# A change to a kernel

A Trainium2 kernel in raw Bass. Each change is traced through the code before it is run; then its result is given, and at the end why.

## The inputs

From the reference program:

~~~python
D_MODEL = 1024
BATCH = 1
SEQ = 512
DEPTH = 1
DEC_BATCH = 8
DEC_SEQ = 8
PAST_LEN = 4096
PAGE_SIZE = 128
MIX_WIDTH = D_MODEL
SB_HEAD_DIM = 64
SB_WIDTH = MIX_WIDTH // 2
SB_HEADS = SB_WIDTH // SB_HEAD_DIM
SB_SCALE = SB_HEAD_DIM ** -0.5
SB_BIAS_INIT = -7.0
CONV_CH = MIX_WIDTH - SB_WIDTH
CONV_GROUP_DIM = 64
CONV_GROUPS = CONV_CH // CONV_GROUP_DIM
CONV_K = 3
IN_WIDTH = 3 * SB_WIDTH + 3 * CONV_CH
N_MEM = 256
CA_HEADS = 4
CA_HEAD_DIM = 128
CA_WIDTH = CA_HEADS * CA_HEAD_DIM
CA_SCALE = CA_HEAD_DIM ** -0.5
D_FF = ((8 * D_MODEL // 3 + 255) // 256) * 256
BLOCK_Q = 128
EPS = 1e-6
kernel_name = "hymba_stickbreak_shortconv_decode_step"
~~~

The reference program's inputs, by name, type and shape:

~~~text
x_prompt: float32 [1, 512, 1024]
x_sample: float32 [8, 8, 1024]
mem_prompt: float32 [1, 256, 1024]
cache_sb_k: float32 [1, 320, 128, 8, 64]
cache_sb_v: float32 [1, 320, 128, 8, 64]
cache_mem_k: float32 [1, 8, 256, 4, 128]
cache_mem_v: float32 [1, 8, 256, 4, 128]
state_conv: float32 [1, 8, 2, 512]
page_table: int32 [8, 32]
g_mix: float32 [1, 1024]
w_in: float32 [1, 1024, 3072]
sb_bias: float32 [1, 8]
w_conv: float32 [1, 3, 512]
g_attn_out: float32 [1, 512]
g_conv_out: float32 [1, 512]
w_out: float32 [1, 1024, 1024]
g_mem: float32 [1, 1024]
g_ca: float32 [1, 1024]
w_cq: float32 [1, 1024, 512]
w_ck: float32 [1, 1024, 512]
w_cv: float32 [1, 1024, 512]
w_co: float32 [1, 512, 1024]
g_ffn: float32 [1, 1024]
w_gate: float32 [1, 1024, 2816]
w_up: float32 [1, 1024, 2816]
w_down: float32 [1, 2816, 1024]
g_final: float32 [1024]
~~~

## The kernel

This version passes the check below. Parts that the changes do not touch are left out, as marked.

~~~python
from contextlib import ExitStack
import numpy as np
import concourse.bass as bass
from concourse import mybir
F32 = mybir.dt.float32
F32R = mybir.dt.float32r
I32 = mybir.dt.int32
ALU = mybir.AluOpType
ACT = mybir.ActivationFunctionType
AX = mybir.AxisListType
P = 128
D = 1024
KD = D // P
SEQ = 512
# ... lines 15 to 17 left out
T = SEQ + NS
HALF = T // 2
HEADS, HD = 8, 64
HP = HEADS * HD // P
CH = 512
KC = CH // P
PAGES = 32
NMEM = 256
MT = NMEM // P
CAH = 4
# ... lines 28 to 32 left out
SLOTW = 256
# ... lines 34 to 36 left out
def hybrid_layer(nc, x_p, x_s, mem, ck, cv, cmk, cmv, st_conv, ptab, g_mix, w_in, sb_bias, w_conv,
# ... lines 38 to 41 left out
    with ctx:
# ... lines 43 to 51 left out
        def at(name, shape, off, dt=F32):
            return nc.alloc_sbuf_tensor_at(name, [P] + shape, dt, offset=off)
        def sem(name):
            return ctx.enter_context(nc.semaphore(name))
        R_X, R_H, R_P = region(KD * T * 4), region(2 * KD * T * 4), region(24 * T * 4)
        R_W, R_M, R_K = region(6 * 8192), region(16384), region(8192)
        R_V, R_C, R_R = region(14336), region(4096), region(2304 + 1024 + 1024 + 320)
# ... lines 59 to 61 left out
        pT = at("pT", [24, T], R_P)
        w_raw = [at(f"w_raw{i}", [8, SLOTW], R_W + i * 8192) for i in range(2)]
        w_hi = [at(f"w_hi{i}", [8, SLOTW], R_W + (4 - 2 * i) * 8192, F32R) for i in range(2)]
# ... lines 65 to 68 left out
        cs = at("cs", [KC, 18], R_R + 4352)
        x_sq = at("x_sq", [D], R_P)
        x_dg = at("x_dg", [5, P], R_P + 4096)
        x_tok = at("x_tok", [5, D], R_P + 18432)
        mT = at("mT", [KD, NMEM], R_K)
        m_dg = at("m_dg", [MT, P], R_P + 6656)
        m_tok = at("m_tok", [MT, D], R_V)
        st_rows = at("st_rows", [CH], R_V + 8192)
        vec_rows = at("vec_rows", [P], R_V + 10240)
        m_hi = at("m_hi", [KD, NMEM], R_M, F32R)
        m_lo = at("m_lo", [KD, NMEM], R_M + 8192, F32R)
        mkT = at("mkT", [CAH, NMEM], R_K)
        mv_tok = at("mv_tok", [MT, CH], R_K + 4096)
        v_tok = at("v_tok", [5, CH], R_V)
        mvT = at("mvT", [CAH, NMEM], R_V + 10240)
        k_rows = at("k_rows", [5, CH], R_H + 16384)
        c_sum = at("c_sum", [T], R_V)
        c_sq = at("c_sq", [T], R_V + 2304)
        rstd_c = at("rstd_c", [T], R_V + 10240)
        T_Q, T_K, T_A, T_B, T_C, T_U = 0, 4, 8, 12, 16, 20
        mk_rows = at("mk_rows", [MT, CH], R_P + T_B * T * 4)
        cs_rows = at("cs_rows", [CH], R_P + T_B * T * 4 + 4096)
        beta = at("beta", [2, SEQ], R_P + T_B * T * 4)
        om = at("om", [2, SEQ], R_P + T_B * T * 4 + 4096)
        aw = at("aw", [2, SEQ], R_P + T_U * T * 4)
        awT = at("awT", [2, 4, P], R_P + T_U * T * 4 + 4096)
        run = at("run", [2, SEQ + 1], R_M)
        q_fix = at("q_fix", [SEQ], R_M + 4224)
        k_fix = at("k_fix", [SEQ], R_M + 6272)
        v_fix = at("v_fix", [4, P], R_M + 8320)
        q_bd = at("q_bd", [2, HP, 32], R_M + 10368)
        beta_s = at("beta_s", [SEQ], R_M + 11392)
        om_s = at("om_s", [SEQ], R_M + 13440)
        aw_s = at("aw_s", [SEQ], R_H + 32768)
        awT_s = at("awT_s", [4, P], R_H + 34816)
        zeros = at("zeros", [32], region(128))
        run_s = at("run_s", [SEQ + 1], region(2080))
# ... lines 106 to 108 left out
        kT = at("kT", [2, HP, SEQ], R_W + 32768)
        sq_a = at("sq_a", [KC, T], R_P)
        caq = at("caq", [CAH, T], R_P)
        caoT = at("caoT", [CAH, T], R_P + CAH * T * 4)
        R_CA = R_P + 2 * CAH * T * 4
        prob = at("prob", [2, 4, NMEM], R_CA)
        probT = at("probT", [2, MT, SEQ], R_CA + 8192)
# ... lines 116 to 119 left out
        mem_off = [R_M + i * 4096 for i in range(4)] + [R_V + i * 4096 for i in range(3)] + \
# ... lines 121 to 125 left out
        f_hi = at("f_hi", [12, T], R_P, F32R)
        f_lo = at("f_lo", [12, T], R_P + 12 * T * 4, F32R)
# ... lines 128 to 131 left out
        y_rows = at("y_rows", [5, D], R_P)
# ... lines 133 to 141 left out
        stT = at("stT", [KC, 2 * BS], R_C + 3520)
# ... lines 143 to 150 left out
        def tiled(ap, f=P):
            return ap.rearrange("p (a f) -> p a f", f=f)
        def kview(w):
            return w[0].rearrange("(k p) n -> p k n", p=P)
        views = {"inb": kview(w_in)[:, :, T_B * P:], "in": kview(w_in), "ck": kview(w_ck), "cv": kview(w_cv), "out": kview(w_out),
                 "cq": kview(w_cq), "co": kview(w_co), "gate": kview(w_gate), "up": kview(w_up),
                 "down": kview(w_down)}
        STAGES = [("inb", 8, 3), ("in", 8, 3), ("ck", 8, 1), ("cv", 8, 1), ("out", 8, 2), ("cq", 8, 1), ("co", 4, 2),
                  ("gu0", 8, 6), ("down0", 6, 4), ("gu1", 8, 5), ("down1", 5, 4)]
        FF0 = (0, 12)
        NAMES = [name for name, _, _ in STAGES]
        KN = {name: kn for name, kn, _ in STAGES}
        PAIRS = {name: pairs for name, _, pairs in STAGES}
        SLOT0 = {name: sum(2 * p for _, _, p in STAGES[:i]) for i, name in enumerate(NAMES)}
        s_id, s_x = sem("identity_loaded"), [sem(f"x_loaded{i}") for i in range(3)]
        s_const, s_m, s_pt = sem("consts_loaded"), sem("mem_loaded"), sem("ptab_loaded")
        s_set = sem("ones_and_token_set")
        s_tr, s_ev = sem("unit_transposed"), [sem("bank4_copied"), sem("bank5_copied")]
# ... lines 169 to 175 stand in the diff
        s_hi = {n: sem(f"operand_hi_{n}") for n in ("inb", "ck", "out", "cq", "co", "gu0")}
        NORMS = ["inb", "ck", "att", "conv", "cq", "gu0", "fin"]
        s_acc = {n: sem(f"square_added_{n}") for n in ("out", "co", "down1")}
        s_sq = {n: sem(f"squares_{n}") for n in NORMS}
        s_sum = {n: sem(f"sums_{n}") for n in NORMS}
        s_ms = {n: sem(f"meansq_{n}") for n in NORMS}
        s_rt = {n: sem(f"root_{n}") for n in NORMS}
        s_evac = {n: sem(f"evacuated_{n}") for n in NAMES}
        s_dve = sem("vector_step")
        s_out, s_kv_out = sem("outputs_stored"), sem("kv_rows_stored")
        s_conv, s_cs = sem("conv_done"), sem("conv_rows_staged")
        s_sig = sem("sigmoid_done")
        s_h, s_hid = sem("hidden_step"), sem("hidden_ready")
        s_y, s_sq_early, s_mix = sem("y_rstd"), sem("early_squares"), sem("mixer_scaled")
        p_ = {n: sem(f"prompt_{n}") for n in ("qk_fixed", "bias_fixed", "v_fixed", "score", "beta", "om", "scan", "weight", "tr",
                                              "copied_a", "copied_d", "out", "out_copied")}
        m_ = {n: sem(f"sample_{n}") for n in ("queries", "k_copied_a", "k_copied_d", "score", "beta",
                                              "om", "run", "weight", "tr", "tr_copied", "pv",
                                              "rows", "rows_tr", "rows_copied")}
        s_kp = [sem("k_pages0"), sem("k_pages1")]
        s_vp = [sem("v_pages0"), sem("v_pages1")]
        s_ktr = sem("k_page_transposed")
        c_ = {n: sem(f"cross_{n}") for n in ("score", "max", "exp", "prob", "tr", "tr_copied", "out", "out_copied",
                                             "queries", "zeroed", "rows", "rows_tr")}
        s_cmk, s_cmv = sem("mem_k_loaded"), [sem("mem_v_loaded0"), sem("mem_v_loaded1")]
        steps, grants = [0], [0]
        def step(dve, ins):
            steps[0] += 1
            ins.then_inc(s_dve, 1)
            dve.wait_ge(s_dve, steps[0])
        def grant(semaphore, n):
            grants[0] += 1
            nc.vector.memset(token[0:1, grants[0]:grants[0] + 1], 0.0).then_inc(semaphore, n)
        units = []
        def batch(pairs_):
            a = len(units)
            units.extend(pairs_)
            return range(a, len(units))
        def rows_of(m):
            return P if m < NB else NS
        def to_tokens(src, k0, m, dst):
            r = rows_of(m)
            return [src[:, k0 + j, m * P:m * P + r] for j in range(4)], tiled(dst[0:r, :])
        U_X = batch([([x_tok[0:rows_of(m), m, (4 * kh + j) * P:(4 * kh + j + 1) * P] for j in range(4)],
                      xT[:, 4 * kh:4 * kh + 4, m * P:m * P + rows_of(m)]) for m in range(5) for kh in range(2)])
        U_VEC = batch([([vec_rows[0:NVEC, :]], cvec[:, :].rearrange("p (a f) -> p a f", a=1)),
                       ([st_rows[0:2 * BS, j * P:(j + 1) * P] for j in range(4)], stT[:, :, :])])
        U_M = batch([([m_tok[:, m, (4 * kh + j) * P:(4 * kh + j + 1) * P] for j in range(4)],
# ... lines 224 to 231 stand in the diff
        U_Y = batch([to_tokens(yT, 4 * kh, m, y_rows[:, m, kh * 512:(kh + 1) * 512])
                     for m in range(5) for kh in range(2)])
        def copied(eng, u):
            eng.wait_ge(s_ev[0], u // 2 + 1)
            eng.wait_ge(s_ev[1], (u + 1) // 2)
        def tr_pe(pe, us):
            for u in us:
                srcs, _ = units[u]
                if u >= 2:
                    pe.wait_ge(s_ev[u % 2], u // 2)
                for j, src in enumerate(srcs):
                    p_in, f = src.shape[0], src.shape[-1]
                    op = nc.tensor.transpose(ps[0:f, 4 + u % 2, j * P:j * P + p_in], src, ident[0:p_in, 0:p_in])
                op.then_inc(s_tr, 1)
        def tr_copy(eng, us, scale=None):
            for u in us:
                srcs, dst = units[u]
                p_in, f = srcs[0].shape[0], srcs[0].shape[-1]
                eng.wait_ge(s_tr, u + 1)
                bank = tiled(ps[0:f, 4 + u % 2, 0:len(srcs) * P])[:, :, 0:p_in]
                c = scale(u) if scale else None
                if eng is nc.vector:
                    op = nc.vector.tensor_copy(dst, bank) if c is None else \
                        nc.vector.tensor_scalar(dst, bank, c, None, ALU.mult)
                else:
                    op = nc.scalar.activation(dst, bank, ACT.Copy, scale=1.0 if c is None else c)
                op.then_inc(s_ev[u % 2], 1)
        def even(us):
            return [u for u in us if u % 2 == 0]
        def odd(us):
            return [u for u in us if u % 2]
        def rms_sum(dve, name, buf, kt):
            dve.wait_ge(s_sq[name], 1)
            while kt > 2:
                kt //= 2
                step(dve, nc.vector.tensor_tensor(buf[:, 0:kt, :], buf[:, 0:kt, :], buf[:, kt:2 * kt, :], ALU.add))
            nc.vector.tensor_tensor(buf[:, 0, :], buf[:, 0, :], buf[:, 1, :], ALU.add).then_inc(s_sum[name], 1)
        def rms_pe(pe, name, total, n, after=None):
            if after:
                pe.wait_ge(s_rt[after], 1)
# ... lines 272 to 277 left out
        def rms_root(act, name, dst, n, feats):
            nc.scalar.preload_act_table(ACT.Sqrt)
            act.wait_ge(s_ms[name], 1)
            nc.scalar.activation(halves(dst), ps[:, 6:8, 0:n // 2], ACT.Sqrt,
                                 bias=cst[:, 0:1], scale=1.0 / feats).then_inc(s_rt[name], 1)
        def rms_inv(dve, name, buf):
            dve.wait_ge(s_rt[name], 1)
            step(dve, nc.vector.reciprocal(buf, buf))
        def hi_parts(act, name, src, g0, tiles, dst0=0):
            for k in tiles:
                scale = 1.0 if g0 is None else cvec[:, g0 + k:g0 + k + 1]
                hi = m_hi if name == "ck" else h_hi
                nc.scalar.activation(hi[:, dst0 + k, :], src[:, k, :], ACT.Copy, scale=scale).then_inc(s_hi[name], 1)
        def lo_parts(dve, name, src, g0, tiles, dst0=0, done=0):
            hi, lo = (m_hi, m_lo) if name == "ck" else (h_hi, h_lo)
            for n, k in enumerate(tiles):
                dve.wait_ge(s_hi[name], done + n + 1)
                h = hi[:, dst0 + k, :].bitcast(F32)
                if g0 is None:
                    op = nc.vector.tensor_tensor(lo[:, dst0 + k, :], src[:, k, :], h, ALU.subtract)
                else:
                    op = nc.vector.scalar_tensor_tensor(out=lo[:, dst0 + k, :], in0=src[:, k, :],
# ... lines 300 to 302 left out
        def load_stage(sp, name, grants=()):
            n0, kn = SLOT0[name], KN[name]
            def body(i):
                for s in range(2):
                    sp.wait_ge(s_wlo, i * 2 + (n0 + s - 1))
                    if name[:2] == "gu":
                        src = views["gate" if s == 0 else "up"][:, :, bass.ds(i * SLOTW + FF0[int(name[2])] * P, SLOTW)]
                    elif name[:4] == "down":
                        k0 = FF0[int(name[4])] + s * kn
                        src = views["down"][:, k0:k0 + kn, bass.ds(i * SLOTW, SLOTW)]
                    else:
                        src = views[name][:, :, bass.ds(i * (2 * SLOTW) + s * SLOTW, SLOTW)]
                    sp.dma_start(w_raw[s][:, 0:kn, :], src).then_inc(s_full[s], 16)
            if n0 == 0:
                with sp.Fori(1, PAIRS[name]) as i:
                    body(i)
            else:
                with sp.Fori(0, PAIRS[name]) as i:
                    body(i)
        def split_hi(act, name, i, s):
            act.wait_ge(s_full[s], i * 16 + (SLOT0[name] * 8 + 16))
            nc.scalar.activation(w_hi[s][:, 0:KN[name], :], w_raw[s][:, 0:KN[name], :], ACT.Copy).then_inc(s_whi, 1)
        def split_stage(act, name, more=None, between=None, after=None, first=True):
            prev = NAMES[NAMES.index(name) - 1] if name != "inb" else None
            for s in range(2 if first else 0):
                if prev:
                    act.wait_ge(s_tile[prev], 4 * PAIRS[prev] - 2 + 2 * s)
                split_hi(act, name, 0, s)
                if s == 0 and between:
                    between()
            if after:
                after()
            if more:
                more(0)
            if PAIRS[name] > 1:
                with act.Fori(1, PAIRS[name]) as i:
                    for s in range(2):
                        act.wait_ge(s_tile[name], i * 4 + (2 * s - 2))
                        split_hi(act, name, i, s)
                    if more:
                        more(i)
# ... lines 344 to 360 stand in the diff
            kn, down = KN[name], name[:4] == "down"
            parts = [(a, min(a + HALF, n)) for a in range(0, n, HALF)]
            def products(s, t, ks, begin, end, k0=0):
                for k in ks:
                    for w, (weights, x) in enumerate(((w_hi, hi), (w_hi, lo), (w_lo, hi))):
                        for hf, (a, b) in enumerate(parts):
# ... lines 367 to 371 left out
            def slot(i, s, gu=None):
                pe.wait_ge(s_wlo, i * 2 + (SLOT0[name] + s + 1))
                for t in range(2):
                    if gu:
                        pe.wait_ge(s_free[gu], 4 * PAIRS[gu] + 1 + t)
                    elif not down:
                        pe.wait_ge(s_free[name], i * 4 + (2 * s + t + 1))
                    elif s == 0:
                        pe.wait_ge(s_free[name], i * 2 + (t + 1))
# ... lines 381 to 393 stand in the diff
                    hook()
                products(0, 1, range(kn), True, True).then_inc(s_tile[name], 1)
                slot(0, 1)
                if PAIRS[name] > 1:
                    with pe.Fori(1, PAIRS[name]) as i:
                        for s in range(2):
                            slot(i, s)
            elif down:
                gu = "gu" + name[4]
                pe.wait_ge(s_h, 8 * PAIRS["gu0"] * int(name[4]) + 24)
# ... lines 404 to 406 left out
                with pe.Fori(1, PAIRS[name]) as i:
                    for s in range(2):
                        slot(i, s)
            else:
                with pe.Fori(0, PAIRS[name]) as i:
                    for s in range(2):
                        slot(i, s)
        def gemm_out(pe):
            def products(s, t, conv, ks):
                for k in ks:
                    for w, (weights, x) in enumerate(((w_hi, h_hi), (w_hi, h_lo), (w_lo, h_hi))):
                        for hf in range(2):
                            op = nc.tensor.matmul(ps[:, (0 if conv else 4) + 2 * t + hf, 0:HALF],
                                                  weights[s][:, k + (KC if conv else 0), t * P:(t + 1) * P],
                                                  x[:, k + (0 if conv else KC), hf * HALF:(hf + 1) * HALF],
                                                  start=k == 0 and w == 0, stop=k == KC - 1 and w == 2)
                return op
            def slot(i, s):
                pe.wait_ge(s_wlo, i * 2 + (SLOT0["out"] + s + 1))
                for t in range(2):
# ... lines 427 to 433 stand in the diff
            rms_pe(pe, "att", sq_a[:, 0, :], T, "conv")
            products(0, 1, True, range(KC))
            pe.wait_ge(s_wlo, SLOT0["out"] + 1)
            for k in range(KC):
                pe.wait_ge(s_op["out"], KC + k + 1)
                op = products(0, 0, False, [k])
            op.then_inc(s_tile["out"], 1)
            pe.wait_ge(s_rt["att"], 1)
            products(0, 1, False, range(KC)).then_inc(s_tile["out"], 1)
            slot(0, 1)
            with pe.Fori(1, PAIRS["out"]) as i:
# ... lines 445 to 458 left out
        def pair(t):
            return ps[:, 2 * t:2 * t + 2, 0:HALF]
        def tile_of(dst, i):
            return dst[:, bass.ds(i, 1), :].rearrange("p o (a b) -> p (o a) b", a=2)
        def evac_scaled(dve, name, dst, scale):
            with dve.Fori(0, PAIRS[name]) as i:
                for j in range(4):
# ... lines 466 to 476 stand in the diff
            if total is not None:
                step(dve, nc.vector.memset(total[:, :], 0.0))
            def tile(i, j, last=False):
                dve.wait_ge(s_tile[name], i * 4 + (j + 3 if down else j + 1))
                x = tile_of(xT, i * n + j)
                if name == "out":
# ... lines 483 to 500 left out
            with dve.Fori(0, PAIRS[name] - peeled) as i:
                for j in range(n):
                    tile(i, j)
            for j in range(n if peeled else 0):
                tile(PAIRS[name] - 1, j, j == n - 1)
# ... lines 506 to 517 left out
        def cross_act(act):
            nc.scalar.preload_act_table(ACT.Exp)
            cross_exp(act, 0)
            tr_copy(act, even(U_SMK[0]))
            for u in range(UNITS):
                act.wait_ge(c_["tr"], u + 1)
                if u < CAH:
                    nc.scalar.activation(probT[:, u % 2, :, :], ps[:, 2 * (u % 2):2 * (u % 2) + 2, :], ACT.Copy)\
                        .then_inc(c_["tr_copied"], 1)
                else:
                    act.wait_ge(c_["zeroed"], u - CAH + 1)
                    for m in range(MT):
                        src = ps[:, 2 * (u % 2) + m, 0:P].rearrange("p (h b t) -> p b h t", h=CAH, b=4)
                        dst = own(u)[:, :, m, :].rearrange("p b (h n) -> p b h n", h=CAH)
# ... lines 532 to 542 left out
                if u < CAH:
                    dst, src = caoT[:, u, 0:SEQ], ps[:, 6 + u % 2, :]
                else:
                    nc.scalar.activation(ca_rows[:, :], ps[:, 6 + u % 2, 0:P], ACT.Copy).then_inc(c_["rows"], 1)
                    act.wait_ge(c_["rows_tr"], u - CAH + 1)
                    dst = caoT[:, :, SEQ + 32 * (u - CAH):SEQ + 32 * (u - CAH) + 32]
                    src = tiled(ps[:, 6 + u % 2, P:2 * P], 32)
                nc.scalar.activation(dst, src, ACT.Copy).then_inc(c_["out_copied"], 1)
# ... lines 551 to 627 left out
        def cross_pe(pe):
            pe.wait_ge(s_evac["cq"], 1)
# ... lines 630 to 666 left out
        def _(sp):
# ... lines 668 to 672 left out
            sp.dma_start(w_raw[0][:, :, :], views["inb"][:, :, 0:SLOTW]).then_inc(s_full[0], 16)
# ... lines 674 to 681 left out
            sp.dma_start(w_raw[1][:, :, :], views["inb"][:, :, SLOTW:2 * SLOTW]).then_inc(s_full[1], 16)
            sp.dma_start(m_tok[:, :, :], mem[0].rearrange("(m p) n -> p m n", p=P)).then_inc(s_m, 16)
            sp.dma_start(ptb[0:1, :], ptab.rearrange("(o b) n -> o (b n)", o=1)).then_inc(s_pt, 16)
            for name in ("inb", "in", "ck", "cv"):
                load_stage(sp, name)
            sp.wait_ge(s_pt, 16)
            with sp.Fori(0, GROUPS) as g:
                for c in range(CP):
                    load_pages(sp, g, c, ck, k_page, s_kp, s_ktr, 8)
            sp.wait_ge(m_["pv"], 8 * GROUPS + 1)
            load_stage(sp, "out")
            def load_mem(src, b, place):
                return sp.dma_start(place[:, :, :], src[0, b].rearrange("(m p) h d -> p m (h d)", p=P))
# ... lines 695 to 708 left out
        def _(pool):
            for name in ("inb", "in", "ck", "cv"):
                lo_stage(pool, name)
            pool.wait_ge(s_pt, 16)
            with pool.Fori(0, GROUPS) as g:
                for c in range(CP):
                    load_pages(pool, g, c, cv, v_page, s_vp, m_["pv"], 1)
            for name in NAMES[NAMES.index("out"):]:
                lo_stage(pool, name)
        @block.scalar
# ... lines 719 to 725 stand in the diff
            split_hi(act, "inb", 0, 1)
            for m in range(5):
                act.wait_ge(s_x[m // 2], 16)
                nc.scalar.activation(x_sq[0:rows_of(m), :], x_tok[0:rows_of(m), m, :], ACT.Square,
                                     accum_out=x_ss[0:rows_of(m), m:m + 1]).then_inc(s_sq["inb"], 1)
                act.wait_ge(s_sq["inb"], m + 1)
            nc.scalar.preload_act_table(ACT.Sqrt)
            act.wait_ge(s_ms["inb"], 1)
            nc.scalar.activation(rstd[:, 0:SEQ], ps[:, 6, 0:SEQ], ACT.Sqrt, bias=cst[:, 0:1], scale=1.0 / D)
            nc.scalar.activation(rstd[:, SEQ:T], ps[:, 7, 0:NS], ACT.Sqrt, bias=cst[:, 0:1], scale=1.0 / D)\
                .then_inc(s_rt["inb"], 1)
            act.wait_ge(s_m, 16)
            for m in range(MT):
                if m:
                    act.wait_ge(s_sq["ck"], m)
                nc.scalar.activation(x_sq[:, :], m_tok[:, m, :], ACT.Square,
                                     accum_out=x_ss[:, 5 + m:6 + m]).then_inc(s_sq["ck"], 1)
            with act.Fori(1, PAIRS["inb"]) as i:
                for s in range(2):
                    act.wait_ge(s_tile["inb"], i * 4 + (2 * s - 2))
                    split_hi(act, "inb", i, s)
            def before_in():
                tr_copy(act, even(U_M))
            def bias_and_memory():
                act.wait_ge(s_bmm, 1)
                nc.scalar.activation(bias_p[:, 0, :], ps[:, 6, 0:HEADS], ACT.Copy).then_inc(s_bc, 1)
                nc.scalar.activation(bias_p[:, 1, :], ps[:, 6, 0:HEADS], ACT.Copy, scale=-1.0).then_inc(s_bc, 1)
                nc.scalar.activation(bias_s[:, 0:1], ps[:, 7, 0:1], ACT.Copy).then_inc(s_bc, 1)
                nc.scalar.activation(bias_s[:, 1:2], ps[:, 7, 0:1], ACT.Copy, scale=-1.0).then_inc(s_bc, 1)
                nc.scalar.activation(rstd_m[:, :], ps[:, 7, P:P + NMEM], ACT.Sqrt, bias=cst[:, 0:1], scale=1.0 / D)\
                    .then_inc(s_rt["ck"], 1)
                copied(act, U_M[-1])
                hi_parts(act, "ck", mT, G_MEM, range(KD))
            def norm_conv():
                rms_root(act, "conv", rstd_c[:, :], T, CH)
            def kv_rows():
                tr_copy(act, even(U_VT))
                tr_copy(act, even(U_KT))
                copied(act, U_KT[-1])
                for src, dst_p, dst_s in ((v_tok, out_v_p, out_v_s), (k_rows, out_k_p, out_k_s)):
                    act.dma_start(dst_p[0, 0].rearrange("(m p) h d -> p m (h d)", p=P), src[:, 0:NB, :])\
                        .then_inc(s_kv_out, 16)
                    act.dma_start(dst_s[0].rearrange("b t h d -> (b t) (h d)"), src[0:NS, NB, :])\
# ... lines 769 to 778 stand in the diff
            for src, dst in ((mk_rows, out_mk), (mv_tok, out_mv)):
                act.dma_start(dst[0, 0].rearrange("(m p) h d -> p m (h d)", p=P), src[:, :, :]).then_inc(s_out, 16)
            def copy_k(g, c):
                for q in range(0, 8, 2):
                    if q == 0:
                        act.wait_ge(m_["score"], g * 9 + (c + 1))
                    act.wait_ge(s_ktr, g * 64 + (8 * c + q + 17))
                    nc.scalar.activation(kT[:, q // 4, :, (q % 4) * P:(q % 4 + 1) * P], tiled(ps[:, q % 3, :]),
                                         ACT.Copy).then_inc(m_["k_copied_a"], 1)
# ... lines 788 to 794 left out
            def copy_weights(S, new):
                act.wait_ge(m_["tr"], S + 2)
                if new:
                    nc.scalar.activation(awT_s[:, 0, :], ps[:, 4, 0:P], ACT.Copy).then_inc(m_["tr_copied"], 1)
                else:
                    nc.scalar.activation(awT_s[:, :, :], tiled(ps[:, 4, :]), ACT.Copy).then_inc(m_["tr_copied"], 1)
# ... lines 801 to 810 left out
            def prompt_out(g, qb):
                act.wait_ge(p_["out"], g * 4 + (qb + 2))
                act.wait_ge(s_bc, 4)
                nc.scalar.activation(pT[:, bass.ds(g + T_A, 1), qb * P:(qb + 1) * P].rearrange("p o n -> p (o n)"),
                                     ps[:, 4, 0:P], ACT.Copy).then_inc(p_["out_copied"], 1)
            def fix_prompt(g, c):
# ... lines 817 to 819 left out
                nc.scalar.activation(q_fix[:, :], pT[:, bass.ds(g + (T_Q + G), 1), 0:SEQ].rearrange("p o n -> p (o n)"),
                                     ACT.Copy).then_inc(p_["qk_fixed"], 1)
                nc.scalar.activation(k_fix[:, :], pT[:, bass.ds(g + (T_K + G), 1), 0:SEQ].rearrange("p o n -> p (o n)"),
                                     ACT.Copy).then_inc(p_["qk_fixed"], 1)
                nc.scalar.activation(bias_fix[:, :, :], bias_p[:, :, bass.ds(g * 2 + 2 * G, 2)], ACT.Copy)\
                    .then_inc(p_["bias_fixed"], 1)
                act.wait_ge(p_["bias_fixed"], g + (G + 1))
            def group(g, last):
                for c in range(8):
                    sample_sigmoids(g * 9 + (c + 1), SEQ)
# ... lines 830 to 835 left out
                        prompt_sigmoids(g, c // 2)
                    else:
                        act.wait_ge(p_["tr"], g * 4 + (c // 2 + 2))
                        nc.scalar.activation(awT[:, 0, 0:c // 2 + 1, :], tiled(ps[:, 5, 0:(c // 2 + 1) * P]), ACT.Copy)\
                            .then_inc(p_["copied_a"], 1)
                if not last:
                    sample_sigmoids(g * 9 + 9, NS)
# ... lines 843 to 852 stand in the diff
                if not last:
                    copy_weights(g * 9 + 9, True)
            fix_prompt(0, 0)
            sample_sigmoids(0, NS)
            copy_k(0, 0)
            copy_weights(0, True)
            act.wait_ge(s_out, 16 * 4)
            with act.Fori(0, GROUPS - 1) as g:
# ... lines 861 to 864 left out
            hi_parts(act, "out", pT[:, T_A:T_A + KC, :], G_ATT, range(KC), KC)
            nc.scalar.activation(sq_a[:, 3, 0:SEQ], pT[:, T_A + 3, 0:SEQ], ACT.Square)
            nc.scalar.activation(sq_a[:, :, SEQ:T], pT[:, T_A:T_A + KC, SEQ:T], ACT.Square).then_inc(s_sq["att"], 1)
            act.wait_ge(m_["pv"], 8 * GROUPS + 2)
            split_hi(act, "out", 0, 1)
            rms_root(act, "att", rstd[:, :], T, CH)
            split_stage(act, "out", first=False)
            def operand(name, g0, prev):
                def run_():
                    act.wait_ge(s_tile[prev], 4 * PAIRS[prev])
# ... lines 875 to 878 left out
            split_stage(act, "cq", between=operand("cq", G_CA, "out"),
# ... lines 880 to 885 left out
            split_stage(act, "co", first=False)
# ... lines 887 to 890 left out
                        nc.scalar.activation(sbuf_[:, t, :], gbuf[:, t, :], ACT.Sigmoid).then_inc(s_sig, 1)
                return more
            def after_gu0():
                rms_root(act, "gu0", rstd[:, :], T, D)
                nc.scalar.preload_act_table(ACT.Sigmoid)
            split_stage(act, "gu0", sigmoid_of("gu0"), between=operand("gu0", G_FFN, "co"), after=after_gu0)
# ... lines 897 to 902 stand in the diff
            act.wait_ge(s_y, 1)
            for m in range(5):
                tr_copy(act, even(U_Y[2 * m:2 * m + 2]), lambda u: y_r[0:rows_of((u - U_Y[0]) // 2), (u - U_Y[0]) // 2:(u - U_Y[0]) // 2 + 1])
                copied(act, U_Y[2 * m + 1])
                if m < NB:
                    act.dma_start(y_p[0, m * P:(m + 1) * P, :], y_rows[:, m, :]).then_inc(s_out, 16)
            act.dma_start(y_s.rearrange("b t n -> (b t) n"), y_rows[0:NS, NB, :]).then_inc(s_out, 16)
        @block.vector
        def _(dve):
            nc.vector.memset(ones[:, :], 1.0).then_inc(s_set, 1)
            nc.vector.memset(cst[:, :], EPS).then_inc(s_set, 1)
            grant(s_free["inb"], 2)
            dve.wait_ge(s_id, 16)
            tr_copy(dve, odd(U_X))
            copied(dve, U_VEC[-1])
            lo_parts(dve, "inb", xT, G_MIX, range(KD))
            nc.vector.tensor_scalar(bias_dg[0:HEADS, :], ident[0:HEADS, 0:HEADS], bias_col[0:HEADS, 0:1], None,
                                    ALU.mult).then_inc(s_set, 1)
            for m in range(5):
                dve.wait_ge(s_sq["inb"], m + 1)
                op = nc.vector.tensor_scalar(x_dg[0:rows_of(m), m, :], ident[0:rows_of(m), :],
                                             x_ss[0:rows_of(m), m:m + 1], None, ALU.mult)
            op.then_inc(s_sum["inb"], 1)
            rms_inv(dve, "inb", rstd[:, :])
            for m in range(MT):
                dve.wait_ge(s_sq["ck"], m + 1)
                op = nc.vector.tensor_scalar(m_dg[:, m, :], ident, x_ss[:, 5 + m:6 + m], None, ALU.mult)
            op.then_inc(s_sum["ck"], 1)
            evac_scaled(dve, "inb", pT[:, T_B:, :], rstd[:, :])
            tr_copy(dve, odd(U_M))
            grant(s_free["in"], 2)
            step(dve, nc.vector.memset(c_sum[:, :], 0.0))
            def convolve(k):
                w = [cvec[:, W_CONV + 4 * j + k:W_CONV + 4 * j + k + 1] for j in range(3)]
                u, y = pT[:, T_U + k, :], pT[:, T_C + k, :]
                us, ys = (a[:, SEQ:T].rearrange("p (b t) -> p b t", t=TS) for a in (u, y))
                st = stT[:, k, :].rearrange("p (b j) -> p b j", j=2)
                def add(dst, src, wj):
                    step(dve, nc.vector.scalar_tensor_tensor(out=dst, in0=src, scalar=wj, in1=dst,
                                                             op0=ALU.mult, op1=ALU.add))
                step(dve, nc.vector.tensor_tensor(u, y, u, ALU.mult))
                step(dve, nc.vector.tensor_scalar(y, u, w[2], None, ALU.mult))
                add(y[:, 1:SEQ], u[:, 0:SEQ - 1], w[1])
                add(y[:, 2:SEQ], u[:, 0:SEQ - 2], w[0])
# ... lines 947 to 950 left out
                nc.vector.tensor_copy(cs[:, k, 0:2], u[:, SEQ - 2:SEQ])
                nc.vector.tensor_copy(cs[:, k, 2:18].rearrange("p (b j) -> p b j", j=2), us[:, :, TS - 2:TS])
            def convolve_end(k):
                y = pT[:, T_C + k, :]
                step(dve, nc.vector.tensor_tensor(y, y, pT[:, T_B + k, :], ALU.mult))
                step(dve, nc.vector.tensor_tensor(c_sq[:, :], y, y, ALU.mult))
                step(dve, nc.vector.tensor_tensor(c_sum[:, :], c_sum[:, :], c_sq[:, :], ALU.add))
            for j in range(4 * PAIRS["in"]):
                dve.wait_ge(s_tile["in"], j + 1)
                step(dve, nc.vector.tensor_tensor(halves(pT[:, j, :]), pair(j % 2), halves(rstd[:, :]), ALU.mult))
                grant(s_free["in"], 1)
                if j < 2 * KC:
                    (convolve if j % 2 == 0 else convolve_end)(j // 2)
                elif j == 2 * KC:
                    grant(s_sum["conv"], 1)
                    lo_parts(dve, "ck", mT, G_MEM, range(KD))
            grant(s_evac["in"], 1)
            rms_inv(dve, "ck", rstd_m[:, :])
            grant(s_free["ck"], 2)
# ... lines 970 to 993 stand in the diff
            for name, n in (("score", 1), ("weight", 2), ("tr", 1), ("out", 1), ("out_copied", 1)):
                grant(p_[name], n)
            for name, n in (("k_copied_a", 4), ("k_copied_d", 4), ("weight", 1),
                            ("tr", 1), ("tr_copied", 1), ("rows", 1), ("rows_copied", 1)):
                grant(m_[name], n)
            def copy_k(g, c):
                for q in range(1, 8, 2):
# ... lines 1001 to 1003 left out
                    nc.vector.tensor_copy(kT[:, q // 4, :, (q % 4) * P:(q % 4 + 1) * P], tiled(ps[:, q % 3, :]))\
                        .then_inc(m_["k_copied_d"], 1)
            def weights(S, R, w):
                dve.wait_ge(m_["om"], S + 1)
                if w == NS:
                    nc.vector.memset(run_s[:, w:w + 1], 1.0).then_inc(m_["run"], 1)
                    dve.wait_ge(m_["run"], R + 1)
                    R = R + 1
                nc.vector.tensor_tensor_scan(run_s[:, 0:w][:, ::-1], om_s[:, 0:w][:, ::-1], om_s[:, 0:w][:, ::-1],
                                             run_s[:, w:w + 1], ALU.mult, ALU.bypass).then_inc(m_["run"], 1)
                dve.wait_ge(m_["run"], R + 1)
                dve.wait_ge(m_["tr"], S + 1)
                nc.vector.tensor_tensor(aw_s[:, 0:w], beta_s[:, 0:w], run_s[:, 1:w + 1], ALU.mult)\
                    .then_inc(m_["weight"], 1)
                dve.wait_ge(m_["weight"], S + 2)
                nc.vector.tensor_copy(run_s[:, SEQ:SEQ + 1], run_s[:, 0:1]).then_inc(m_["run"], 1)
                dve.wait_ge(m_["run"], R + 2)
            def prompt_weights(g, qb):
                nk = (qb + 1) * P
                for h2 in range(2):
                    dve.wait_ge(p_["om"], g * 8 + (2 * qb + h2 + 1))
                    nc.vector.tensor_tensor_scan(run[:, h2, 0:nk][:, ::-1], om[:, h2, 0:nk][:, ::-1],
# ... lines 1026 to 1030 left out
                    nc.vector.tensor_tensor(aw[:, h2, 0:nk], beta[:, h2, 0:nk], run[:, h2, 1:nk + 1], ALU.mult)\
                        .then_inc(p_["weight"], 1)
            def queries(g, c):
                G = c // 8
                for s in range(2):
                    for h2 in range(2):
                        op = nc.vector.tensor_copy(
                            q_bd[64 * h2:64 * h2 + 64, s, :, 16 * s + 8 * h2:16 * s + 8 * h2 + 8],
                            pT[64 * h2:64 * h2 + 64, T_Q:T_Q + HP, bass.ds(g * 16 + (SEQ + 8 * s + 16 * G), 8)])
# ... lines 1040 to 1045 left out
            def group(g, last):
# ... lines 1047 to 1062 left out
                nc.vector.tensor_copy(o_pair[:, :, :], tiled(ps[:, 6, 0:2 * P])).then_inc(m_["rows"], 1)
# ... lines 1064 to 1092 left out
            def operand_lo(name, g0, prev):
                def run_():
                    dve.wait_ge(s_free[prev], 4 * PAIRS[prev] + 2)
# ... lines 1096 to 1103 left out
            dve.wait_ge(s_evac["cq"], 1)
# ... lines 1105 to 1112 left out
            for half in range(2):
                hidden_dve(dve, half)
                name = f"down{half}"
                grant(s_free[name], 2)
                if half == 0:
                    evac_residual(dve, name)
                    grant(s_free["gu1"], 2)
                else:
                    evac_residual(dve, name, gbuf[:, 0, :], gbuf[:, 1, :], yT)
            grant(s_sum["fin"], 1)
            grant(s_evac["down1"], 1)
            dve.wait_ge(s_rt["fin"], 1)
            step(dve, nc.vector.reciprocal(y_r[:, :], y_r[:, :]))
            grant(s_y, 1)
            for m in range(5):
                tr_copy(dve, odd(U_Y[2 * m:2 * m + 2]), lambda u: y_r[0:rows_of((u - U_Y[0]) // 2), (u - U_Y[0]) // 2:(u - U_Y[0]) // 2 + 1])
        @block.tensor
        def _(pe):
            pe.wait_ge(s_id, 16)
            for m in range(5):
                pe.wait_ge(s_x[m // 2], 16)
                tr_pe(pe, U_X[2 * m:2 * m + 2])
            pe.wait_ge(s_set, 1)
            pe.wait_ge(s_const, 16 * 11)
            tr_pe(pe, U_VEC)
            def bias_and_memory():
                pe.wait_ge(s_m, 16)
                tr_pe(pe, U_M)
                pe.wait_ge(s_set, 3)
                pe.wait_ge(s_rt["inb"], 1)
# ... lines 1143 to 1145 left out
                pe.wait_ge(s_sum["ck"], 1)
# ... lines 1147 to 1150 left out
            def x_rms():
                pe.wait_ge(s_sum["inb"], 1)
# ... lines 1153 to 1156 left out
                op.then_inc(s_ms["inb"], 1)
            gemm(pe, "inb", h_hi, h_lo, peel=True, hook=x_rms)
            bias_and_memory()
            gemm(pe, "in", h_hi, h_lo)
            rms_pe(pe, "conv", c_sum, T, "ck")
            pe.wait_ge(s_evac["in"], 1)
            tr_pe(pe, U_VT)
# ... lines 1164 to 1173 stand in the diff
                for h2 in range(2):
                    r = slice(64 * h2, 64 * h2 + 64)
                    nc.tensor.matmul(ps[:, 5 + 2 * h2, 0:(qb + 1) * P], q_fix[r, qb * P:(qb + 1) * P],
                                     k_fix[r, 0:(qb + 1) * P], start=True, stop=False)
                for h2 in range(2):
                    op = nc.tensor.matmul(ps[:, 5 + 2 * h2, qb * P:(qb + 1) * P], ident, cc[:, C_CMASK:C_CMASK + P],
                                          start=False, stop=True)
# ... lines 1181 to 1209 left out
            def new_scores(g, c):
# ... lines 1211 to 1214 left out
                for s in range(2):
                    for j in range(HP):
                        op = nc.tensor.matmul(ps[32 * j:32 * j + 32, 3, 0:NS], q_bd[:, s, j, :],
                                              pT[:, T_K + j, SEQ:T], start=False, stop=s == 1)
# ... lines 1219 to 1236 left out
            def new_transposes(g, c):
# ... lines 1238 to 1241 left out
                nc.tensor.transpose(ps[:, 4, 0:P], aw_s[:, 0:P], ident).then_inc(m_["tr"], 1)
# ... lines 1243 to 1346 left out
~~~

## The check

Each version is built for the chip and then run in the instruction-level simulator with its race detector on. The run must end, and the outputs must be finite and agree with the reference within bounds. A version can fail by a data race, a semaphore race, a deadlock, NaN or inf, wrong values, a read of memory that it has not written, or a refusal by the build. The simulator fills memory that was never written with NaN and refuses most reads of bytes that still belong to an earlier tile.

## Change 1, to the kernel above

~~~diff
--- before.py
+++ after.py
@@ -169,7 +169,7 @@
         s_bmm, s_bc = sem("bias_product"), sem("bias_copied")
         s_full = [sem("weights_loaded0"), sem("weights_loaded1")]
         s_whi, s_wlo = sem("weights_hi"), sem("weights_lo")
-        s_half_hi, s_half_lo = sem("out_half_slot_hi"), sem("out_half_slot_lo")
+        s_half_hi, s_half_lo = sem("half_slot_hi"), sem("half_slot_lo")
         s_tile = {n: sem(f"tile_{n}") for n in NAMES}
         s_free = {n: sem(f"banks_{n}") for n in NAMES}
         s_op = {n: sem(f"operand_{n}") for n in ("inb", "ck", "out", "cq", "co", "gu0")}
@@ -224,8 +224,7 @@
                       mT[:, 4 * kh:4 * kh + 4, m * P:(m + 1) * P]) for m in range(MT) for kh in range(2)])
         U_VT = batch([to_tokens(pT, T_A, m, v_tok[:, m, :]) for m in range(5)])
         U_KT = batch([to_tokens(pT, T_K, m, k_rows[:, m, :]) for m in range(5)])
-        U_CS = batch([([cs[:, j, :] for j in range(4)], tiled(cs_rows[0:18, :]))])
-        U_MK = batch([([src[:, j, m * P:(m + 1) * P] for j in range(4)], tiled(dst[:, m, :]))
+        U_MK = batch([([cs[:, j, :] for j in range(4)], tiled(cs_rows[0:18, :]))] + [([src[:, j, m * P:(m + 1) * P] for j in range(4)], tiled(dst[:, m, :]))
                       for src, dst in ((mkT, mk_rows), (mvT, mv_tok)) for m in range(MT)])
         U_SMK = [batch([([smk_tok[b][:, m, j * P:(j + 1) * P] for j in range(4)], smkT[:, b, :, m * P:(m + 1) * P])
                         for b in (2 * i, 2 * i + 1) for m in range(MT)]) for i in range(4)]
@@ -344,17 +343,24 @@
         def split_lo(s, ks):
             return nc.gpsimd.tensor_tensor(w_lo[s][:, ks, :], w_raw[s][:, ks, :], w_hi[s][:, ks, :].bitcast(F32),
                                            ALU.subtract)
+        def split_hi_halves(act, name, first, second):
+            act.wait_ge(s_full[0], SLOT0[name] * 8 + 16)
+            nc.scalar.activation(w_hi[0][:, first, :], w_raw[0][:, first, :], ACT.Copy).then_inc(s_half_hi, 1)
+            nc.scalar.activation(w_hi[0][:, second, :], w_raw[0][:, second, :], ACT.Copy).then_inc(s_whi, 1)
+        LOW, HIGH = slice(0, KC), slice(KC, 2 * KC)
         def lo_stage(pool, name):
             def body(i, s):
                 pool.wait_ge(s_whi, i * 2 + (SLOT0[name] + s + 1))
                 split_lo(s, slice(0, KN[name])).then_inc(s_wlo, 1)
-            if name == "out":
-                pool.wait_ge(s_half_hi, 1)
-                split_lo(0, slice(KC, 2 * KC)).then_inc(s_half_lo, 1)
+            halved = name in ("inb", "out")
+            if halved:
+                n = ("inb", "out").index(name) + 1
+                pool.wait_ge(s_half_hi, n)
+                split_lo(0, LOW if n == 1 else HIGH).then_inc(s_half_lo, 1)
                 pool.wait_ge(s_whi, SLOT0[name] + 1)
-                split_lo(0, slice(0, KC)).then_inc(s_wlo, 1)
+                split_lo(0, HIGH if n == 1 else LOW).then_inc(s_wlo, 1)
                 body(0, 1)
-            with pool.Fori(1 if name == "out" else 0, PAIRS[name]) as i:
+            with pool.Fori(1 if halved else 0, PAIRS[name]) as i:
                 for s in range(2):
                     body(i, s)
         def gemm(pe, name, hi, lo, n=T, peel=False, hook=None, prev=None):
@@ -381,13 +387,18 @@
                     products(s, t, range(kn), not down or s == 0, not down or s == 1, s * kn if down else 0)\
                         .then_inc(s_tile[name], 1)
             if peel:
-                pe.wait_ge(s_wlo, SLOT0[name] + 1)
+                if name == "inb":
+                    pe.wait_ge(s_half_lo, 1)
+                else:
+                    pe.wait_ge(s_wlo, SLOT0[name] + 1)
                 if prev:
                     pe.wait_ge(s_free[prev], 4 * PAIRS[prev] + 2)
                 else:
                     pe.wait_ge(s_free[name], 2)
                 for k in range(kn):
                     pe.wait_ge(s_op[name], k + 1)
+                    if name == "inb" and k == KC:
+                        pe.wait_ge(s_wlo, 1)
                     op = products(0, 0, [k], k == 0, k == kn - 1)
                 op.then_inc(s_tile[name], 1)
                 if hook:
@@ -427,7 +438,7 @@
                     pe.wait_ge(s_free["out"], i * 4 + (2 * s + t + 1))
                     products(s, t, True, range(KC))
                     products(s, t, False, range(KC)).then_inc(s_tile["out"], 1)
-            pe.wait_ge(s_half_lo, 1)
+            pe.wait_ge(s_half_lo, 2)
             for k in range(KC):
                 pe.wait_ge(s_op["out"], k + 1)
                 products(0, 0, True, [k])
@@ -466,11 +477,12 @@
                     dve.wait_ge(s_tile[name], i * 4 + (j + 1))
                     nc.vector.tensor_tensor(tile_of(dst, i * 4 + j), pair(j % 2), halves(scale), ALU.mult)\
                         .then_inc(s_free[name], 1)
-        def evac_mem(dve, name, dst):
+        def evac_mem(dve, name, dst, between):
             for j in range(4):
                 dve.wait_ge(s_tile[name], j + 1)
                 nc.vector.tensor_tensor(dst[:, j, :], ps[:, 2 * (j % 2), 0:NMEM], rstd_m[:, :], ALU.mult)\
                     .then_inc(s_free[name], 1)
+                between(j)
         def evac_residual(dve, name, total=None, square=None, scaled=None, before_last_sum=None):
             down = name[:4] == "down"
             n = 2 if down else 4
@@ -719,7 +731,7 @@
         def _(act):
             act.wait_ge(s_set, 2)
             tr_copy(act, even(U_X))
-            split_hi(act, "inb", 0, 0)
+            split_hi_halves(act, "inb", LOW, HIGH)
             tr_copy(act, U_VEC)
             copied(act, U_VEC[-1])
             hi_parts(act, "inb", xT, G_MIX, range(KD))
@@ -769,10 +781,9 @@
                         .then_inc(s_kv_out, 16)
             split_stage(act, "in", between=before_in, after=bias_and_memory)
             split_stage(act, "ck", between=norm_conv, after=kv_rows)
-            split_stage(act, "cv")
+            split_stage(act, "cv", between=lambda: tr_copy(act, even(U_MK[0:3])))
             nc.scalar.preload_act_table(ACT.Sigmoid)
-            tr_copy(act, even(U_CS))
-            tr_copy(act, even(U_MK))
+            tr_copy(act, even(U_MK[3:5]))
             copied(act, U_MK[-1])
             act.dma_start(out_c_p[0, 0], cs_rows[0:2, :]).then_inc(s_out, 16)
             act.dma_start(out_c_s[0].rearrange("b k n -> (b k) n"), cs_rows[2:18, :]).then_inc(s_out, 16)
@@ -843,10 +854,7 @@
                     fix_prompt(g, 8)
                 else:
                     hi_parts(act, "out", pT[:, T_C:T_C + KC, :], None, range(KC))
-                    act.wait_ge(s_full[0], SLOT0["out"] * 8 + 16)
-                    nc.scalar.activation(w_hi[0][:, KC:2 * KC, :], w_raw[0][:, KC:2 * KC, :], ACT.Copy)\
-                        .then_inc(s_half_hi, 1)
-                    nc.scalar.activation(w_hi[0][:, 0:KC, :], w_raw[0][:, 0:KC, :], ACT.Copy).then_inc(s_whi, 1)
+                    split_hi_halves(act, "out", HIGH, LOW)
                     nc.scalar.activation(sq_a[:, 0:3, 0:SEQ], pT[:, T_A:T_A + 3, 0:SEQ], ACT.Square)\
                         .then_inc(s_sq_early, 1)
                 prompt_out(g, 3)
@@ -897,6 +905,7 @@
             split_stage(act, "down0")
             split_stage(act, "gu1", sigmoid_of("gu1"))
             split_stage(act, "down1")
+            nc.scalar.preload_act_table(ACT.Sqrt)
             act.wait_ge(s_ms["fin"], 1)
             nc.scalar.activation(y_r[:, :], ps[:, 6, 0:5], ACT.Sqrt, bias=cst[:, 0:1], scale=1.0 / D)\
                 .then_inc(s_rt["fin"], 1)
@@ -970,24 +979,29 @@
             grant(s_ktr, 8)
             tr_copy(dve, odd(U_VT))
             tr_copy(dve, odd(U_KT))
-            rms_inv(dve, "conv", rstd_c[:, :])
-            for k in range(KC):
+            nc.vector.memset(zeros[:, :], 0.0)
+            nc.vector.memset(aw_s[:, :], 0.0)
+            def inverse(j):
+                if j % 2:
+                    half = rstd_c[:, (j // 2) * HALF:(j // 2 + 1) * HALF]
+                    step(dve, nc.vector.reciprocal(half, half))
+            def norm(k):
                 y = pT[:, T_C + k, :]
                 step(dve, nc.vector.scalar_tensor_tensor(out=y, in0=y, scalar=cvec[:, G_CONV + k:G_CONV + k + 1],
                                                          in1=rstd_c[:, :], op0=ALU.mult, op1=ALU.mult))
-            evac_mem(dve, "ck", mkT)
+            dve.wait_ge(s_rt["conv"], 1)
+            evac_mem(dve, "ck", mkT, inverse)
+            grant(s_evac["ck"], 1)
             grant(s_free["cv"], 2)
-            evac_mem(dve, "cv", mvT)
+            tr_copy(dve, odd(U_MK[0:3]))
+            evac_mem(dve, "cv", mvT, norm)
             grant(s_evac["cv"], 1)
             grant(m_["pv"], 2)
             dve.wait_ge(s_kv_out, 16 * 4)
             grant(s_ktr, 8)
-            tr_copy(dve, odd(U_CS))
-            tr_copy(dve, odd(U_MK))
+            tr_copy(dve, odd(U_MK[3:5]))
             dve.wait_ge(s_tile["cv"], 4)
-            nc.vector.memset(run[:, :, :], 1.0)
-            nc.vector.memset(zeros[:, :], 0.0)
-            nc.vector.memset(aw_s[:, :], 0.0)
+            nc.vector.memset(run[:, :, P:SEQ + 1:P], 1.0)
             step(dve, nc.vector.memset(q_bd[:, :, :, :], 0.0))
             copied(dve, U_MK[-1])
             nc.vector.memset(v_tok[NS:P, NB, :], 0.0)
@@ -1164,10 +1178,11 @@
             tr_pe(pe, U_KT)
             pe.wait_ge(s_op["ck"], KD)
             gemm(pe, "ck", m_hi, m_lo, NMEM)
+            pe.wait_ge(s_evac["ck"], 1)
+            tr_pe(pe, U_MK[0:3])
             gemm(pe, "cv", m_hi, m_lo, NMEM)
             pe.wait_ge(s_evac["cv"], 1)
-            tr_pe(pe, U_CS)
-            tr_pe(pe, U_MK)
+            tr_pe(pe, U_MK[3:5])
             def prompt_scores(g, qb):
                 if qb == 0:
                     pe.wait_ge(p_["qk_fixed"], g * 2 + 2)
~~~

### Trace

1. The hunks in order.
   - Two semaphores are renamed.
   - `U_CS` is folded into `U_MK`, which becomes five units: cs, mk0, mk1, mv0, mv1.
   - `split_hi_halves` and a `halved` path in `lo_stage` now also serve "inb" (`s_half_hi`, `s_half_lo`, `s_whi`, `s_wlo`, weight slot 0).
   - `gemm` with peel waits on `s_half_lo` for "inb"; `gemm_out` now waits for 2.
   - `evac_mem` gains a callback after each tile.
   - The scalar block moves the copies of `U_MK[0:3]` into the "cv" split and adds a Sqrt preload.
   - The vector block moves the `zeros` and `aw_s` memsets, splits the reciprocal of `rstd_c`, interleaves the conv scaling with the "cv" evacuation, grants `s_evac["ck"]`, and narrows the `run` memset.
   - The tensor block moves three transposes ahead of "cv".

2. Unit numbers. `U_X` has 10 units (0-9), `U_VEC` 2 (10, 11), `U_M` 4 (12-15), `U_VT` 5 (16-20), `U_KT` 5 (21-25). So `U_MK` is 26-30, with cs at 26 as before. `U_MK[0:3]` gives 26 and 28 to ACT and 27 to DVE. `U_MK[3:5]` gives 30 to ACT and 29 to DVE. Banks are still `4 + u % 2`, while the "ck" and "cv" evacuations read banks 0 and 2. Parity and `s_tr` counts agree.

3. Does the halved "inb" slot order every read? ACT writes `w_hi[0]` k 0-3, raising `s_half_hi` to 1, then k 4-7, raising `s_whi` to 1. Pool waits for `s_half_hi` 1, subtracts LOW and raises `s_half_lo` to 1. It then waits for `s_whi` 1, subtracts HIGH and raises `s_wlo` to 1. `body(0, 1)` waits for `s_whi` 2. PE waits for `s_half_lo` 1 for k 0-3, and at `k == KC` for `s_wlo` 1. The trips i = 1 and 2 use the ordinary body with waits 3 to 6. The reload of `w_raw[0]` at i = 1, s = 0 waits for `s_wlo` at 2 + 0 - 1 = 1, which comes after both halves were read.

4. The same semaphores serve "out" later: Pool waits for `s_half_hi` 2 and PE for `s_half_lo` 2. Could the second increment meet the first wait? The "out" halves come behind "in", "ck" and "cv", whose splits need PE tiles issued after PE's first wait, so no. "out" keeps HIGH first, which matches `weights[s][:, k + KC...]` for the conv products.

5. Could the moved transposes deadlock? DVE finishes the four "ck" tiles and grants `s_evac["ck"]` to 1; PE then transposes 26, 27 and 28. ACT, after `s_tile["ck"]` 2 and `split_hi` of "cv" slot 0, waits for `s_tr` 27. Unit 28 needs the bank 4 copy of 26, which ACT does next. DVE copies 27 after its grants. ACT then waits for `s_tile["ck"]` 4, already reached. PE goes on to "cv". No cycle appears.

6. Destinations of the early copies. T = 576, so one pT tile is 2304 bytes and T_B covers 9216 bytes. `mk_rows` takes its first 4096 and `cs_rows` the next 2048. The last reader of T_B is `convolve_end(3)` at j = 7, closed by `step`, long before `s_evac["ck"]`.

7. The early memsets. `zeros` has its own region. `aw_s` lies at `R_H + 32768` and `k_rows` ends at R_H + 26624, so they are apart. DVE has by then waited on every "in" tile, the last use of the h operands there. The `run` memset hits columns 128, 256, 384 and 512, the last column of each `run[:, h2, 1:nk + 1]`. The rest of 0:nk is written by the scan. Lines 1026-1030 are left out, so the scan's initial operand is not seen.

8. The conv scaling: does `rstd_c` still hold its values when `norm` reads it? Reciprocals come first: in the "ck" evacuation `inverse(1)` does columns 0-287 and `inverse(3)` columns 288-575, both stepped, after `s_rt["conv"]` 1. So the inverse is complete before "cv" begins.

9. Addresses next. `rstd_c = at("rstd_c", [T], R_V + 10240)` covers R_V + 10240 to 12544. `mvT = at("mvT", [CAH, NMEM], R_V + 10240)` covers R_V + 10240 to 14336, with 1024 bytes per tile. The two share 2304 bytes. Formerly all four scalings ran before `evac_mem(dve, "cv", mvT)`. The new call is `evac_mem(dve, "cv", mvT, norm)`.

10. Trip j = 0: DVE waits for `s_tile["cv"]` 1 and writes `mvT[:, 0, :]`, bytes 10240 to 11264, which are `rstd_c[0:256]`, incrementing only `s_free["cv"]`. Then `norm(0)` issues at once, reading all 576 columns as `in1=rstd_c[:, :]`. The only wait of `step` follows that read. So a DVE read of freshly written bytes follows the write with no wait between.

11. Is same-engine order enough? The Trainium skill's VectorE page says the drain does not make a same-engine read-after-write safe, and that a tail just written was read stale on trn2. The kernel also places `step` or a wait between its visible dependent DVE pairs, as in `rms_sum`. Nothing orders this pair, so it is a data race on the first trip.

12. Trip j = 1 writes 11264 to 12288, `rstd_c[256:512]`, and `norm(1)` reads it the same way. Trip j = 2 writes 12288 to 13312, the remaining 64 columns and more. Trip j = 3 writes 13312 to 14336, outside `rstd_c`, but `norm(3)` scales by memory values throughout. Even in strict order, conv channels are multiplied by mvT values, so outputs would also be wrong.

13. Remaining places. The Sqrt preload before "fin" only selects the table that the next activation needs. The added grant uses one more `token` column; its width is left out.

14. Weighing. The overlap of `mvT` and `rstd_c` is certain from printed offsets. Two consequences follow: the unordered DVE write and read at the first "cv" tile, and wrong conv values at the output comparison. The race is met during the run, before any comparison, so the forecast is a data race, with wrong values next if the detector let same-engine pairs go.

Verdict before the run: it fails with a data race (chance of passing: 3 in 100).

### Result

The version read memory that it had not written, or went out of bounds.

~~~text
RuntimeError: Attempt to read data for sbuf tensor rstd_c_80 (id: 38) accessed memory that's potentially conflicting with
  - mvT_76 (line 53, 
~~~

## Trying a fix

Step 9 found this overlap: the message, cut after "line 53", names `rstd_c_80` as read and `mvT_76` as conflicting, both from R_V + 10240. The repair must keep `rstd_c` apart until `norm(3)`; R_K + 4096 lies between the last `mT` read and the first `mv_tok` write.

~~~diff
--- before.py
+++ after.py
@@ -85,5 +85,5 @@
         c_sum = at("c_sum", [T], R_V)
         c_sq = at("c_sq", [T], R_V + 2304)
-        rstd_c = at("rstd_c", [T], R_V + 10240)
+        rstd_c = at("rstd_c", [T], R_K + 4096)
         T_Q, T_K, T_A, T_B, T_C, T_U = 0, 4, 8, 12, 16, 20
         mk_rows = at("mk_rows", [MT, CH], R_P + T_B * T * 4)
~~~

The 2304 bytes end at R_K + 6400, clear of `mkT`. The root is written after tile 12 of "in", whose bank grant follows DVE's last `mT` read. Unit 29 writes `mv_tok` on DVE after `norm(3)`; unit 30 waits behind `s_evac["cv"]`. Interleaving stays. A left-out tenant of R_K, or a fault hidden behind the stop, such as in the narrowed `run` memset, is the remaining risk; passing is likely. Chance of passing: 86 in 100.

The patched version passed the check.

The run confirms that the patched version passes the check with both interleavings kept; on a chip it was not run. The patch cures the fault: `rstd_c` and `mvT` no longer share bytes, and no wait was added. Nothing of the change is given up. That no left-out line uses these bytes of R_K meanwhile, and where `rms_pe` raises `s_ms`, was assumed from left-out lines; no hunk was tested alone.

## Why change 1 failed

The check's rule decides: the simulator refuses most reads of bytes that still belong to another tile, and this one is refused. Before the change, all four scalings by `rstd_c[:, :]` ran before `evac_mem(dve, "cv", mvT)`, so the shared place was harmless. The reading line is likely `norm(0)`, the first printed read after an `mvT` write. A chip would be harmed: by the code, conv channels would be scaled by `mvT` values (not run).

The trace in hindsight. Steps 9, 10 and 12 found the cause with correct arithmetic. Step 14 misnamed the failure: "The race is met during the run, before any comparison". It forecast a race between a DVE write and a DVE read, and did not weigh the check's plain statement that the simulator "refuses most reads of bytes that still belong to an earlier tile". That rule applies to a read after the write even where a wait orders the two, so waiting between the two would not have helped. Step 11's hazard, a same-engine read after a write without a semaphore, does stand on the VectorE page, but it is secondary; the patched version no longer has it at this pair, since the two buffers are apart.

To carry over. When a read of one fixed-offset buffer is moved past writes of another, compute both byte ranges; if the bytes read overlap the bytes written, and the first buffer has not been written there again since, this check refuses most such reads as reads of another tensor's bytes, even where a wait orders the read after the writes.
